# Two-layer transformer trunk with attention and recurrent mixers, final RMS norm

A Trainium2 kernel in raw Bass, and a series of changes to it. Each change is traced through the code, then its result is given.

The kernel walks a list of phases, each a set of chunks, 512 columns wide except the 24-column gates, whose weights arrive in slots of a four-deep ring. The scalar engine rounds each slot into `w_hi`, the vector engine forms the remainder `w_lo`, and TensorE accumulates three products per k-tile into banks of `ps`, raising `w_used` per slot. The scalar and vector engines evacuate finished chunks, and the norms of `h` go through `ssq`, `rstd` and the semaphores `ssq_ready`, `ms_ready` and `rms_ready`. The last four slots of the last chunk of `ple1` are multiplied in two passes over the token halves, so that `after` can gate, normalise and store one half while the other is still being multiplied. Order between engines, and between dependent instructions of the scalar, vector or Pool engine, comes from explicit semaphore waits.

## The inputs

The reference program's inputs, by name, type and shape:

~~~text
x: float32 [1, 256, 2048]
p: float32 [2, 1, 256, 256]
g_mix: float32 [2, 2048]
g_ffn: float32 [2, 2048]
g_ple: float32 [2, 2048]
g_final: float32 [2048]
w_in_attn: float32 [1, 2048, 5656]
cmp_pe_k: float32 [1, 32, 128]
cmp_w1_k: float32 [1, 32, 128, 128]
cmp_w2_k: float32 [1, 128, 128]
cmp_pe_v: float32 [1, 32, 128]
cmp_w1_v: float32 [1, 32, 128, 128]
cmp_w2_v: float32 [1, 128, 128]
diff_lq1: float32 [1, 64]
diff_lk1: float32 [1, 64]
diff_lq2: float32 [1, 64]
diff_lk2: float32 [1, 64]
diff_subln: float32 [1, 8, 128]
w_out_attn: float32 [1, 2048, 2048]
w_in_rec: float32 [1, 2048, 4096]
conv_w: float32 [1, 4, 2048]
conv_b: float32 [1, 2048]
lru_wa: float32 [1, 8, 256, 256]
lru_ba: float32 [1, 2048]
lru_wx: float32 [1, 8, 256, 256]
lru_bx: float32 [1, 2048]
lru_lambda: float32 [1, 2048]
w_out_rec: float32 [1, 2048, 2048]
w_ffn_gate: float32 [2, 2048, 5632]
w_ffn_up: float32 [2, 2048, 5632]
w_ffn_down: float32 [2, 5632, 2048]
w_ple_proj: float32 [2, 256, 2048]
w_ple_gate: float32 [2, 2048, 2048]
~~~

## The kernel

This version passes the check below. Parts that the changes do not touch are left out, as marked.

~~~python
from contextlib import ExitStack
import math
import numpy as np
import concourse.bass as bass
from concourse import mybir
F32 = mybir.dt.float32
F32R = mybir.dt.float32r
BF16 = mybir.dt.bfloat16
ALU = mybir.AluOpType
ACT = mybir.ActivationFunctionType
AX_X = mybir.AxisListType.X
P = 128
NT = 2
S = NT * P
D = 2048
KD = D // P
DFF = 5632
KF = DFF // P
CW = 512
EPS = 1e-6
PLE = 256
NRING = 4
HEADS = 8
KVG = 4
HD = 128
NCMP = 15
CSTR = 16
DQK = 64
Q_A, KV_A, G_A = 0, 1024, 2560
Q_B, K_B, V_B = 2584, 3608, 4632
NGATE = 24
NEG = -1e30
BIGF = 3e38
LAM_INIT = 0.8 - 0.6 * math.exp(-0.3 * 0)
LRU_C = 8.0
NBLK = 8
XPAD = 260
START_BANKS = (4, 2)
FINAL = ((("v", 0, 1024), ("v", 1024, 2048)),
         (("v", 0, 512), ("a", 1280, 1664), ("v", 512, 1280), ("a", 1664, 2048)))
WARM_UP = (8, 5)
PERIOD = 256
class Kind:
    def __init__(self, name, evac, banks=0, split=False, moved=0):
        self.name, self.evac, self.banks, self.split = name, evac, banks, split
        self.moved = moved
class Phase:
    def __init__(self, name, pairs, slots, kinds, src, cols, weight, first_turn=None, loop=False,
                 gain=None, dst=None, norm=None, stat=None):
        self.name, self.pairs, self.slots, self.kinds = name, pairs, slots, kinds
        self.src, self.cols, self.weight, self.loop = src, cols, weight, loop
        self.first_turn = first_turn
        self.gain, self.dst = gain, dst
        self.norm = norm
        self.stat = stat
def build_phases():
    resid = Kind("resid", "v", 2, True, moved=3)
    ph = []
    def attn(name, kinds, cols, first=False, slots=(8, 8)):
        ph.append(Phase(name, 1, slots, kinds, "B", cols, ("w_in_attn", "w_in_attn"),
                        first_turn=first, norm=0))
# ... lines 62 to 69 left out
    for layer in range(2):
# ... lines 71 to 84 left out
        last = layer == 1
        ple = Kind("ple", "v", 0 if last else 2, True, moved=0 if last else 3)
        ph.append(Phase(f"ple{layer}", 2, (9, 9), (ple, ple), "A",
                        (0, CW), (f"w_ple_gate{layer}",) * 2, first_turn=True,
                        gain=None if last else 1, dst=None if last else "B", norm=2 + 3 * layer,
# ... lines 90 to 108 left out
def slot_no(p, i, r, j):
    return i * p.per_slot + (p.slot0 + r * p.slots[0] + j)
def chunk_end(p, i, r):
    return slot_no(p, i, r, p.slots[r])
def evac_no(p, i, r):
    e = p.kinds[r].evac
    before = sum(k.evac == e for k in p.kinds[:r])
    return e, i * p.per_v[e] + (p.v0[e] + before + 1)
def is_moved(p, i, r):
    k = p.kinds[r]
    return k.moved > 0 if p.loop else 2 * i + r < k.moved
def banks_of(p, i, r):
    return 0 if is_moved(p, i, r) else p.kinds[r].banks
def chunks_before(p, i, r):
    return [] if p.loop else [divmod(c, 2) for c in range(2 * i + r)]
def turn_no(p, i, r):
    return p.turn0 + sum(banks_of(p, *c) for c in chunks_before(p, i, r))
def hi_no(p, i, r):
    return p.hi0 + sum(banks_of(p, *c) for c in chunks_before(p, i, r) if p.kinds[c[1]].split)
def moves_before(p, i, r):
    return i + p.move0 if p.loop else p.move0 + min(2 * i + r, p.kinds[r].moved)
def move_no(p, i, r):
    return moves_before(p, i, r) + 1
def two_before(p, i, r):
    if isinstance(i, int) and i == 0:
        return (p.before, p.before.pairs - 1, r) if p.before else None
    return (p, i - 1, r)
def slot_shape(p, r, j):
    if is_proj(p, j):
        return 0, 2, 0, CW
    if p.slots[r] == 4:
        return 4 * j, 4, 0, NGATE
    return 2 * j, 2, 0, CW
def is_last(p, i, r):
    return p.name == "ple1" and isinstance(i, int) and (i, r) == (1, 1)
def is_proj(p, j):
    return p.slots[0] == 9 and j == 8
def ring_place(t, j):
    return (t if isinstance(t, int) else j) % NRING
def bank_of_ktile(p, j):
    k0, nk, _, _ = slot_shape(p, 0, j)
    return (k0 + nk - 1) // 2
AT_SOFTPLUS, AT_LAM = 10, 12
AT_GATES = 28
AT_CZ, AT_Z, AT_W2, AT_CSCORE = 31, (32, 36), 41, 42
AT_CT = 45
AT_UNIT = [t for t in range(49, 76) if (t + 2) % 8 != 7] + [*range(81, 89)]
AT_VALUE = (85, 92)
AT_NORM = (90, 94)
AT_OUT = {91: (0,), 92: (1,), 93: (2,), 96: (3,)}
AT_GATE = 20
AT_EXP, AT_SQRT, AT_SCAN = 26, 28, 30
AT_PROD = {44: 0, 52: 1, 60: 2, 67: 3}
AT_SPLIT = {59: 0, 61: 1, 63: 2, 67: 3}
def unit_at(t, lag):
    return AT_UNIT.index(t - lag) if t - lag in AT_UNIT else None
def trunk(nc, x, p, g_mix, g_ffn, g_ple, g_final, w_in_attn, cmp_pe_k, cmp_w1_k, cmp_w2_k,
# ... lines 166 to 171 left out
    with ctx:
        base = (nc.sbuf_base + 63) // 64 * 64
        size = nc.sbuf_usable_end - 64 - base
        ctx.enter_context(nc.sbuf_tensor("slab", [P, size - 64], mybir.dt.uint8))
        top = [base]
        def at(name, shape, dt, offset):
            return nc.alloc_sbuf_tensor_at(name, [P, *shape], dt, offset=offset)
        def put(name, shape, dt=F32):
            n = int(np.prod(shape)) * (2 if dt == BF16 else 4)
            t = at(name, shape, dt, top[0])
            top[0] += (n + 31) // 32 * 32
            return t
# ... lines 184 to 194 left out
        vecT = put("vecT", [3, P])
        ident = put("ident", [P])
        maskd = put("maskd", [3, P])
        maskc = put("maskc", [NT, 16])
# ... lines 199 to 202 left out
        rstd = put("rstd", [7, NT])
        tiny = put("tiny", [16])
        nmax = put("nmax", [2, NT])
        esum = put("esum", [2, NT])
# ... lines 207 to 216 left out
        X = {"A": (at("xa_hi", [KD, S], F32R, a_off), at("xa_lo", [KD, S], F32R, a_off + KD * S * 4)),
# ... lines 218 to 253 left out
        ps = ctx.enter_context(nc.psum_tensor("ps", [P, 8, CW], F32))
        TP, EX = 4, 6
        def sem(name):
            return ctx.enter_context(nc.semaphore(name))
# ... lines 258 to 260 left out
        raw_in = [sem(f"raw_in{s}") for s in range(NRING)]
        hi_ready, lo_ready, w_used = sem("hi_ready"), sem("lo_ready"), sem("w_used")
        evac = {"v": sem("evac_v"), "a": sem("evac_a")}
        turned, turn_hi, turn_used = sem("turned"), sem("turn_hi"), sem("turn_used")
# ... lines 265 to 297 left out
        W = {"w_in_attn": w_in_attn[0], "w_out_attn": w_out_attn[0], "w_in_rec": w_in_rec[0],
# ... lines 299 to 305 left out
        W = {k: v.rearrange("(k p) n -> p k n", p=P) for k, v in W.items()}
        GAIN = {0: 0, 1: 16, 3: 48, 4: 64, 5: 80}
        def gain_ap(g, k):
            return vecT[:, 0, k + 16 * g:k + 16 * g + 1]
# ... lines 310 to 322 left out
        def run(eng, run_chunk, after):
            for q, step in walk(run_chunk, after):
                with eng.Fori(1, q.pairs) as i:
                    step(q, i, 0, (q, i - 1, 1))
                    step(q, i, 1, (q, i, 0))
        sgT = sg[:].rearrange("p m c -> p (m c)").rearrange("p (k t) -> p k t", k=4)
        def tiles_of(t, c):
            return t[:, slice(4 * c, 4 * c + 4) if isinstance(c, int) else bass.ds(4 * c, 4), :]
        def column(q, i, r):
            return i if q.loop else 2 * i + r
        def finished_at(q, i, r, j, prev):
            c = None
            if j == 0 and prev and prev[0].slots[prev[2]] <= 9:
                c = two_before(q, i, r)
            elif j == 8 and q.slots[r] > 9:
                c = prev
            return c if c is not None and is_moved(*c) else None
        block = ctx.enter_context(nc.Block())
        @block.sync
        def _(sp):
# ... lines 343 to 366 left out
            def run_chunk(q, i, r, prev):
# ... lines 368 to 389 left out
                if q.name == "xb" and i == 0 and r == 1:
                    sp.wait_ge(w_used, q.slot0)
                    for n, w in enumerate((lru_wa, lru_wx)):
                        sp.dma_start(lru_w[:, n], w[0].rearrange("b (k p) e -> p b k e", p=P)
                                     ).then_inc(lru_in, 16)
                if q.name == "ple1" and i == 0 and r == 1:
                    sp.wait_ge(w_used, q.slot0)
                    sp.dma_start(gf[:], g_final.partition_broadcast(P)).then_inc(gf_in, 16)
            def after(prev):
                parts, done = 0, {"v": 0, "a": 0}
                for m in range(NT):
                    for e, c0, c1 in FINAL[m]:
                        parts, done[e] = parts + 1, done[e] + 1
                        sp.wait_ge(fin_ready[e], done[e])
                        sp.dma_start(out[0].rearrange("(m p) d -> p m d", p=P)[:, m, c0:c1], fin[:, m, c0:c1]
                                     ).then_inc(stored, 16)
                sp.wait_ge(stored, 16 * parts)
            run(sp, run_chunk, after)
        @block.gpsimd
        def _(pool):
            n = 0
            def step(ins):
                nonlocal n
                n += 1
                ins.then_inc(pool_step, 1)
                pool.wait_ge(pool_step, n)
            step(nc.gpsimd.memset(ident[:], 0.0))
            nc.gpsimd.affine_select(out=ident[:], in_=ident[:], compare_op=ALU.not_equal, fill=1.0,
                                    base=0, pattern=[[-1, P]], channel_multiplier=1).then_inc(ident_ready, 1)
            nc.gpsimd.memset(vrow[:], 0.0).then_inc(vrow_clear, 1)
            step(nc.gpsimd.memset(maskd[:], 0.0))
            step(nc.gpsimd.memset(maskc[:], 0.0))
            step(nc.gpsimd.memset(validc[:], 1.0))
            for b in (0, 2):
                step(nc.gpsimd.affine_select(out=maskd[:, b], in_=maskd[:, b], compare_op=ALU.is_ge,
                                             fill=NEG, base=0, pattern=[[-1, P]], channel_multiplier=1))
            for t, fill in ((maskc, NEG), (validc, 0.0)):
                for m in range(NT):
                    step(nc.gpsimd.affine_select(out=t[:, m], in_=t[:, m], compare_op=ALU.is_ge,
                                                 fill=fill, base=m * P - (2 * CSTR - 1),
                                                 pattern=[[-CSTR, 16]], channel_multiplier=1))
            nc.gpsimd.memset(tiny[:], 0.0).then_inc(consts, 1)
        @block.scalar
        def _(act):
            def split_slot(q, i, r, j):
                t = slot_no(q, i, r, j)
                s = ring_place(t, j)
                _, nk, _, w = slot_shape(q, r, j)
                n = nk * w
                act.wait_ge(raw_in[s], dma_no(t, s))
                if not (isinstance(t, int) and t < NRING):
                    act.wait_ge(w_used, t - (NRING - 1))
                nc.scalar.activation(w_hi[:, s, 0:n], raw[:, s, 0:n], ACT.Copy).then_inc(hi_ready, 1)
            def evacuate(q, i, r):
                kind = q.kinds[r].name
                if q.kinds[r].evac != "a" and kind != "ple":
                    return
                if not is_last(q, i, r):
                    act.wait_ge(w_used, chunk_end(q, i, r) - (kind == "ple"))
                act.wait_ge(rstd_ready, q.norm + 1)
                for m in range(NT):
                    acc = ps[:, 2 * r + m, :]
                    rs = rstd[:, q.norm, m:m + 1]
                    if kind == "gate":
                        if m == 0 and not (isinstance(i, int) and i == 0):
                            act.wait_ge(tiles_ready, move_no(q, i - 1, 1))
                        elif m == 0:
                            act.wait_ge(tiles_ready, q.move0)
                        ins = nc.scalar.activation(sg[:, m], acc, ACT.Silu, scale=rs)
                    elif kind == "ple":
                        if m == 0 and 2 * i + r > 0:
                            act.wait_ge(evac["v"], evac_no(q, i, r)[1] - 1)
                        if m == 0:
                            act.wait_ge(tiles_ready, moves_before(q, i, r))
                        ins = nc.scalar.activation(sg[:, m], acc, ACT.Sigmoid, scale=rs)
                    else:
                        if m == 0:
                            act.wait_ge(turned, turn_no(q, i, r))
                        ins = nc.scalar.activation(stage[:, m], acc, ACT.Copy if kind == "qk" else
                                                   ACT.Gelu_apprx_tanh, scale=rs)
                ins.then_inc(sg_ready if kind == "ple" else evac["a"], 1)
            def turn_split(dst, k0, t0, gain, bank=4, banks=(0, 1)):
                for b in banks:
                    act.wait_ge(turned, t0 + (b + 1))
                    for f in range(2):
                        o = dst[0][:, k0 + 2 * b + f, :] if isinstance(k0, int) else \
                            dst[0][:, bass.ds(k0 + (2 * b + f), 1), :]
                        src = ps[:, bank + b, f * S:(f + 1) * S]
                        if gain is None:
                            ins = nc.scalar.activation(o, src, ACT.Copy)
                        else:
                            ins = nc.scalar.activation(o, src, ACT.Copy, scale=gain(k0 + 2 * b + f))
                    ins.then_inc(turn_hi, 1)
            def round_tiles(q, i, r):
                c = column(q, i, r)
                hi = X[q.dst][0]
                act.wait_ge(tiles_turned, move_no(q, i, r))
                if q.gain is None:
                    ins = nc.scalar.activation(tiles_of(hi, c), sgT, ACT.Copy)
                else:
                    for k in range(4):
                        ins = nc.scalar.activation(hi[:, 4 * c + k], sgT[:, k], ACT.Copy,
                                                   scale=gain_ap(q.gain, 4 * c + k))
                ins.then_inc(tiles_hi, 1)
            def squares(stat, c, wait=None):
                for m in range(NT):
                    if wait:
                        act.wait_ge(*wait[m])
                    n = (4 * stat + c) * NT + m
                    if n:
                        act.wait_ge(ssq_ready, n)
                    nc.scalar.activation(junk[:], h[:, m, c * CW:(c + 1) * CW], ACT.Square,
                                         accum_out=ssq[:, stat, m, c:c + 1]).then_inc(ssq_ready, 1)
            def root(stat):
                act.wait_ge(ms_ready, stat + 1)
                nc.scalar.activation(rstd[:, stat], rstd[:, stat], ACT.Sqrt).then_inc(rms_ready, 1)
            def aftermath(q, i, r):
                k = q.kinds[r]
                col = column(q, i, r)
                if k.split and banks_of(q, i, r):
                    g = (lambda kt: gain_ap(q.gain, kt)) if q.gain is not None else None
                    turn_split(X[q.dst], 4 * col, turn_no(q, i, r), g)
                if q.stat is not None:
                    done = evac["v"], evac_no(q, i, r)[1]
                    first = (ple_half, 4 * (q.name == "ple1") + col + 1) if k.name == "ple" else done
                    squares(q.stat, col, (first, done))
                    if col == 3:
                        root(q.stat)
            def run_chunk(q, i, r, prev):
                if not prev:
                    return
                in_attention = q.norm == 0 or q.name == "out0"
                for j in range(q.slots[r]):
                    if j == 7 and in_attention:
                        aftermath(*prev)
                    if in_attention:
                        attention(slot_no(q, i, r, j) - NRING)
                    split_slot(q, i, r, j)
                    if (c := finished_at(q, i, r, j, prev)) is not None:
                        round_tiles(*c)
                    if j == 1 and prev[0].slots[prev[2]] == 4:
                        aftermath(*two_before(q, i, r))
                    if j == 7 and not in_attention:
                        aftermath(*prev)
                    if q.norm == 3 or q.name == "out1":
                        griffin(slot_no(q, i, r, j) - NRING - named["xb"].slot0)
                    if q.name == "qa" and j < 2:
                        for c in (2 * j, 2 * j + 1):
                            act.wait_ge(x_in[c], 16)
                            squares(0, c)
                    if q.name == "qa" and j == 2:
                        root(0)
                    if j == 3:
                        evacuate(*prev)
                    if q.name == "ffn0" and isinstance(i, int) and r == 0 and j == 1:
                        act.wait_ge(p_turned, 1)
                        for layer in range(2):
                            ins = nc.scalar.activation(
                                pT_hi[:, layer], ps[:, EX + layer, :].rearrange("p (k t) -> p k t", k=2), ACT.Copy)
                        ins.then_inc(p_hi, 1)
            def after(prev):
                q, i, r = prev
                for m in range(NT):
                    acc, rs = ps[:, 2 * r + m, :], rstd[:, q.norm, m:m + 1]
                    if m:
                        nc.scalar.activation(tiny[:, 12:13], ident[:, 0:1], ACT.Sigmoid)
                        act.wait_ge(w_used, chunk_end(q, i, r) - 1)
                    else:
                        act.wait_ge(last_gate, 1)
                        act.wait_ge(evac["v"], evac_no(q, i, r)[1] - 1)
                    nc.scalar.activation(sg[:, m], acc, ACT.Sigmoid, scale=rs).then_inc(sg_ready, 1)
                    nc.scalar.activation(tiny[:, 13 + m:14 + m], ident[:, 0:1], ACT.Sqrt)
                    if m:
                        act.wait_ge(evac["v"], evac_no(q, i, r)[1])
                    else:
                        act.wait_ge(ple_half, 8)
                    act.wait_ge(ssq_ready, 4 * NT * (q.stat + 1) - NT + m)
                    nc.scalar.activation(junk[:], h[:, m, 3 * CW:4 * CW], ACT.Square,
                                         accum_out=ssq[:, q.stat, m, 3:4]).then_inc(ssq_ready, 1)
                    act.wait_ge(ms_ready, q.stat + 1 + m)
                    nc.scalar.activation(rstd[:, q.stat, m:m + 1], rstd[:, q.stat, m:m + 1], ACT.Sqrt
                                         ).then_inc(rms_ready, 1)
                for m in range(NT):
                    for e, c0, c1 in FINAL[m]:
                        if e == "a":
                            act.wait_ge(fin_part, 4 + m)
                            act.wait_ge(rstd_ready, q.stat + 1 + m)
                            nc.scalar.activation(fin[:, m, c0:c1], fin[:, m, c0:c1], ACT.Copy,
                                                 scale=rstd[:, q.stat, m:m + 1]).then_inc(fin_ready["a"], 1)
            def attention(t):
                if t == AT_SOFTPLUS:
                    act.wait_ge(sp_arg, 1)
                    nc.scalar.activation(sp_t[:, 1], sp_t[:, 0], ACT.Exp, scale=-1.0).then_inc(sp_exp, 1)
                if t == AT_LAM:
                    act.wait_ge(lam_dots, 1)
                    nc.scalar.activation(tiny[:, 2:4], tiny[:, 0:2], ACT.Exp).then_inc(lam_exps, 1)
                if t == AT_GATES:
                    act.wait_ge(turn_used, turn_no(named["gkvc"], 0, 1))
                    nc.scalar.activation(gates_sb[:], gates_sb[:], ACT.Sigmoid).then_inc(gates_ready, 1)
                if t - 3 in AT_Z:
                    kind = AT_Z.index(t - 3)
                    act.wait_ge(z_done, kind + 1)
                    nc.scalar.activation(gz[:, kind, 0:2 * NCMP], ps[:, EX + kind, 0:2 * NCMP],
                                         ACT.Gelu_apprx_tanh).then_inc(gelu_done, 1)
                if t == AT_CSCORE + 1:
                    act.wait_ge(c_shift, 1)
                    nc.scalar.activation(sc_s[:, :, 0:NCMP], sc_s[:, :, 0:NCMP], ACT.Exp, scale=HD ** -0.5
                                         ).then_inc(c_exp, 1)
                if AT_CT <= t < AT_CT + 4:
                    b = t - AT_CT
                    act.wait_ge(c_T, b + 1)
                    if b >= 2:
                        act.wait_ge(c_pv, b - 1)
                    nc.scalar.activation(pc_T[0:NCMP, b % 2],
                                         ps[0:NCMP, EX, :].rearrange("p (a t) -> p a t", a=4),
                                         ACT.Copy).then_inc(c_Tr, 1)
                if (u := unit_at(t, 2)) is not None:
                    act.wait_ge(pT_made, u + 1)
# ... lines 608 to 632 left out
                if t in AT_NORM:
                    g = AT_NORM.index(t)
                    act.wait_ge(b_ms, g + 1)
                    r4 = rstdb[:, :, 4 * g:4 * g + 4]
                    nc.scalar.activation(r4, r4, ACT.Sqrt).then_inc(b_rms, 1)
                for c in AT_OUT.get(t, ()):
                    turn_split(X["B"], 4 * c, named["out0"].turn0 - 8 + 2 * c,
                               lambda kt: gcol[:, kt:kt + 1])
            def griffin(t):
                n, off = divmod(t - AT_GATE, 4)
                if off == 0 and 0 <= n < NBLK:
# ... lines 644 to 646 left out
                    for g in range(2):
                        for e in range(2):
                            f = 2 * n + e
                            o = xbT[:, f, 0:S] if g == 0 else i_t[:, n % 2, e]
                            ins = nc.scalar.activation(o, ps[:, EX + g, e * S:(e + 1) * S],
                                                       ACT.Sigmoid, bias=vecT[:, 1, 80 + 16 * g + f:81 + 16 * g + f])
                    ins.then_inc(r_sig, 1)
                g, off = divmod(t - AT_EXP, 8)
# ... lines 655 to 662 left out
                if off == 0 and 0 <= g < 4:
                    act.wait_ge(r_m, g + 1)
                    nc.scalar.activation(xbT[:, 4 * g:4 * g + 4, 0:S], th[:, 4 * g:4 * g + 4], ACT.Sqrt
                                         ).then_inc(r_sqrt, 1)
                if t in AT_SPLIT:
                    g = AT_SPLIT[t]
                    act.wait_ge(r_h, g + 1)
                    act.wait_ge(w_used, named["out1"].slot0 - 8 + 2 * g + 2)
                    nc.scalar.activation(X["B"][0][:, 4 * g:4 * g + 4], xc[:, 4 * g:4 * g + 4], ACT.Copy
                                         ).then_inc(r_hi, 1)
            act.dma_start(gmix[0:32], g_mix.rearrange("a (k p) -> (a k) p", p=P)).then_inc(gmix_in, 16)
            act.wait_ge(ident_ready, 1)
            nc.scalar.activation(junk[:, 0:1], ident[:, 0:1], ACT.Copy)
            act.wait_ge(vec_ready, 1)
            for c in range(4):
# ... lines 678 to 682 left out
        def _(dve):
            steps = 0
            def step(ins):
                nonlocal steps
                steps += 1
                ins.then_inc(dve_step, 1)
                dve.wait_ge(dve_step, steps)
            def split_slot(q, i, r, j):
                t = slot_no(q, i, r, j)
                s = ring_place(t, j)
                _, nk, _, w = slot_shape(q, r, j)
                n = nk * w
                dve.wait_ge(hi_ready, t + 1)
                nc.vector.tensor_tensor(w_lo[:, s, 0:n], raw[:, s, 0:n], w_hi[:, s, 0:n].bitcast(F32),
                                        ALU.subtract).then_inc(lo_ready, 1)
            def evacuate(q, i, r):
                k = q.kinds[r]
                kind = k.name
                if k.evac != "v":
                    return
                dve.wait_ge(w_used, chunk_end(q, i, r))
                if kind in ("gates", "kvc", "kvs", "kvw", "xb") or kind == "up" and isinstance(i, int):
                    dve.wait_ge(turned, turn_no(q, i, r))
                if q.norm is not None and kind != "ple":
                    dve.wait_ge(rstd_ready, q.norm + 1)
                if kind == "gates":
# ... lines 709 to 711 left out
                if kind == "up":
                    dve.wait_ge(evac["a"], evac_no(q, i, 0)[1])
                if kind == "ple":
                    dve.wait_ge(sg_ready, 4 * (q.name == "ple1") + 2 * i + r + 1)
                for m in range(NT):
                    acc = ps[:, 2 * r + m, :]
                    rs = rstd[:, q.norm, m:m + 1] if q.norm is not None else None
                    if kind == "resid":
                        o = h[:, m, (2 * i + r) * CW:(2 * i + r + 1) * CW]
                        ins = nc.vector.tensor_tensor(o, acc, o, ALU.add)
                    elif kind == "ple":
                        c = 2 * i + r
                        nc.vector.tensor_tensor(stage[:, m], ps[:, EX + m, :], sg[:, m], ALU.mult
# ... lines 725 to 759 left out
            def turn_tiles(q, i, r, c):
                dve.wait_ge(evac["v"], evac_no(q, i, r)[1])
                col = column(q, i, r)
                rows = stage[:] if q.loop else h[:, :, col * CW:(col + 1) * CW]
                src = rows.rearrange("p m (k d) -> p k m d", k=4)[:, :, :, 32 * c:32 * c + 32]
                dst = sgT[32 * c:32 * c + 32].rearrange("p k (m t) -> p k m t", m=NT)
                for a in range(4):
                    ins = nc.vector.transpose(dst[:, :, :, 32 * a:32 * a + 32], src[32 * a:32 * a + 32])
                if c == 3:
                    ins.then_inc(tiles_turned, 1)
# ... lines 770 to 781 left out
            def mean_square(stat):
                dve.wait_ge(ssq_ready, 4 * NT * (stat + 1))
                step(nc.vector.tensor_reduce(rstd[:, stat], ssq[:, stat], AX_X, ALU.add))
                nc.vector.tensor_scalar(rstd[:, stat], rstd[:, stat], 1.0 / D, EPS, ALU.mult, ALU.add
                                        ).then_inc(ms_ready, 1)
                dve.wait_ge(rms_ready, stat + 1)
                nc.vector.reciprocal(rstd[:, stat], rstd[:, stat]).then_inc(rstd_ready, 1)
                dve.wait_ge(rstd_ready, stat + 1)
# ... lines 790 to 869 left out
            def after(prev):
# ... lines 871 to 873 left out
                for m in range(NT):
                    if m:
                        dve.wait_ge(w_used, chunk_end(q, i, r))
                    else:
                        dve.wait_ge(last_half, 1)
# ... lines 879 to 902 left out
            def final_gain(c):
                cols = slice(c * CW, (c + 1) * CW)
                if c == 0:
                    dve.wait_ge(gf_in, 16)
                dve.wait_ge(evac["v"], evac_no(named["ple1"], c // 2, c % 2)[1])
                for m in range(NT):
                    ins = nc.vector.tensor_tensor(fin[:, m, cols], h[:, m, cols], gf[:, cols], ALU.mult)
                ins.then_inc(fin_part, 1)
            g3 = gates_sb[:, :, :].rearrange("p m (a b) -> p m a b", b=3)
            def softplus_argument():
                lam = vecT[:, 1, 112:128]
                step(nc.vector.tensor_scalar(sp_t[:, 2], lam, -1.0, None, ALU.mult))
                nc.vector.tensor_tensor(sp_t[:, 0], sp_t[:, 2], lam, ALU.max).then_inc(sp_arg, 1)
# ... lines 916 to 931 left out
            def lambda_dots():
                dve.wait_ge(lam_in_sem, 64)
                for n in range(2):
                    step(nc.vector.tensor_tensor_reduce(
                        out=lam_in[:, 2 * n], in0=lam_in[:, 2 * n], in1=lam_in[:, 2 * n + 1], scale=1.0,
                        scalar=0.0, op0=ALU.mult, op1=ALU.add, accum_out=tiny[:, n:n + 1]))
                nc.vector.tensor_copy(tiny[:, 8:9], tiny[:, 0:1]).then_inc(lam_dots, 1)
            def lambda_value():
                dve.wait_ge(lam_exps, 1)
                step(nc.vector.tensor_tensor(tiny[:, 4:5], tiny[:, 3:4], tiny[:, 2:3], ALU.subtract))
                step(nc.vector.tensor_scalar(tiny[:, 5:6], tiny[:, 4:5], -LAM_INIT, None, ALU.add))
                step(nc.vector.memset(gcol[:, 0:HEADS], 1.0))
                step(nc.vector.tensor_scalar(gcol[:, HEADS:KD], vecT[:, 0, 96:104], 1.0 - LAM_INIT, None,
                                             ALU.mult))
# ... lines 946 to 967 left out
            def compressed_weights():
                dve.wait_ge(c_exp, 1)
                step(nc.vector.tensor_reduce(csum[:, 1], sc_s[:, :, 0:NCMP], AX_X, ALU.add))
                for m in range(NT):
                    ins = nc.vector.tensor_tensor(
                        sc_s[:, 8 * m:8 * m + 8, 0:NCMP], sc_s[:, 8 * m:8 * m + 8, 0:NCMP],
                        validc[:, m, 0:NCMP].unsqueeze(1).to_broadcast([P, HEADS, NCMP]), ALU.mult)
                ins.then_inc(c_prob, 1)
                step(nc.vector.reciprocal(csum[:, 2], csum[:, 1]))
            def compressed_gate():
                dve.wait_ge(gates_ready, 1)
                for m in range(NT):
                    step(nc.vector.tensor_tensor(csum[:, 3, 8 * m:8 * m + 8], csum[:, 2, 8 * m:8 * m + 8],
                                                 g3[:, m, :, 0], ALU.mult))
# ... lines 982 to 1002 left out
            def weights_unit(u):
# ... lines 1004 to 1012 left out
                n = c0.stop
                step(nc.vector.tensor_scalar(prob2[:, 0:n], prob[:, b, c1], coef[:, c4, 1:2], tiny[:, 5:6],
                                             ALU.mult, ALU.mult))
                nc.vector.scalar_tensor_tensor(out=prob[:, b, c0], in0=prob[:, b, c0], scalar=coef[:, c4, 0:1],
# ... lines 1017 to 1141 left out
        def _(pe):
            units_turned = 0
            banks_turned = 0
            def warm_up(n):
                for _ in range(n):
                    nc.tensor.matmul(ps[:, 1, 0:P], ident[:], ident[:], start=True, stop=True)
            def transpose4(src, t0, tiles=4, first=None):
                if units_turned:
                    pe.wait_ge(pT_ready, units_turned)
                for f in range(tiles):
# ... lines 1152 to 1155 left out
                    elif f % 2 == 0:
                        pe.wait_ge(turn_used, t0 + (b - 1))
                    for m in range(NT):
                        bank = (t0 + b) % 2 if isinstance(t0, int) else b
                        o = ps[:, (TP + bank) if first is None else (first + b), (f % 2) * S + m * P:(f % 2) * S + (m + 1) * P]
                        ins = nc.tensor.transpose(o, src(m, f), ident[:])
                    if f % 2 == 1:
                        ins.then_inc(turned, 1)
            def multiply_slot(q, i, r, j, rows=range(NT)):
                t = slot_no(q, i, r, j)
                s = ring_place(t, j)
                k0, nk, c0, w = slot_shape(q, r, j)
                pe.wait_ge(lo_ready, t + 1)
                if j == 0:
                    pre = two_before(q, i, r)
                    if pre:
                        e, n = evac_no(*pre)
                        pe.wait_ge(evac[e], n)
                ple_p = is_proj(q, j)
                if ple_p:
                    pe.wait_ge(p_ready, 1)
                    if 2 * i + r:
                        pe.wait_ge(evac["v"], evac_no(q, i, r)[1] - 1)
                    layer = int(q.name[3])
                    xh, xl = pT_hi[:, layer], pT_lo[:, layer]
                else:
                    xh, xl = X[q.src]
                if q.first_turn and isinstance(i, int) and i == 0 and r == 0 and not ple_p:
                    if q.name == "out1":
                        pe.wait_ge(r_lo, j // 2 + 1)
                    elif q.before and (c := maker(q.before, (2 * j + 1) // 4)) and is_moved(*c):
                        pe.wait_ge(tiles_ready, move_no(*c))
                    elif q.before and q.name != "out0":
                        pe.wait_ge(turn_used, turn_no(*c) + j % 2 + 1)
                    else:
                        pe.wait_ge(turn_used, src_turn0(q) + bank_of_ktile(q, j) + 1)
                nkt = 2 if ple_p else (KF if q.src == "H" else KD)
                if q.kinds[r].name == "gates":
                    o = ps[0:NGATE, 2 * r, 0:S]
                    for k in range(k0, k0 + nk):
                        wk = slice((k - k0) * w, (k - k0 + 1) * w)
                        nc.tensor.matmul(o, w_hi[:, s, wk], xh[:, k], start=(k == 0), stop=False)
                        nc.tensor.matmul(o, w_lo[:, s, wk], xh[:, k], start=False, stop=False)
                        ins = nc.tensor.matmul(o, w_hi[:, s, wk], xl[:, k], start=False, stop=(k == nkt - 1))
                    ins.then_inc(w_used, 1)
                    return
                for m in rows:
                    o = ps[:, EX + m if ple_p else 2 * r + m, c0:c0 + w]
                    for k in range(k0, k0 + nk):
                        tok = slice(m * P, (m + 1) * P)
                        wk = slice((k - k0) * w, (k - k0 + 1) * w)
                        nc.tensor.matmul(o, xh[:, k, tok], w_hi[:, s, wk], start=(k == 0), stop=False)
                        nc.tensor.matmul(o, xh[:, k, tok], w_lo[:, s, wk], start=False, stop=False)
                        ins = nc.tensor.matmul(o, xl[:, k, tok], w_hi[:, s, wk], start=False,
                                               stop=(k == nkt - 1))
                if NT - 1 in rows:
                    ins.then_inc(w_used, 1)
                elif j == q.slots[r] - 2:
                    ins.then_inc(last_gate, 1)
                elif j == q.slots[r] - 1:
                    ins.then_inc(last_half, 1)
            def turn(q, i, r):
                nonlocal banks_turned
                k = q.kinds[r]
                if not banks_of(q, i, r):
                    return
                e, n = evac_no(q, i, r)
                pe.wait_ge(evac[e], n)
                t0 = turn_no(q, i, r)
                banks_turned = t0 + k.banks
                if k.name == "gates":
                    for m in range(NT):
                        pe.wait_ge(turn_used, t0 + m - 1)
                        nc.tensor.transpose(ps[:, TP + (t0 + m) % 2, 0:NGATE], stage[0:NGATE, 0, m * P:(m + 1) * P],
                                            ident[0:NGATE, 0:NGATE]).then_inc(turned, 1)
                elif k.name in ("resid", "ple"):
                    c = 2 * i + r
                    transpose4(lambda m, f: h[:, m, c * CW + f * P:c * CW + (f + 1) * P], t0)
                else:
                    transpose4(lambda m, f: stage[:, m, f * P:(f + 1) * P], t0, tiles=2 * k.banks)
            def run_chunk(q, i, r, prev):
                late = range(q.slots[r] - NRING, q.slots[r]) if is_last(q, i, r) else ()
                for m in range(NT if late else 0):
                    for j in range(late[0]) if m == 0 else ():
                        multiply_slot(q, i, r, j)
                    for j in late:
                        multiply_slot(q, i, r, j, (m,))
                for j in () if late else range(0 if prev else 6, q.slots[r]):
                    multiply_slot(q, i, r, j)
                    if prev and j == 3:
                        turn(*prev)
                    if q.norm == 0 or q.name == "out0":
                        attention(slot_no(q, i, r, j))
                    if q.norm == 3 or q.name == "out1":
                        griffin(slot_no(q, i, r, j) - named["xb"].slot0)
                    if q.name == "out0" and i == 1 and r == 1 and j == 5:
                        pe.wait_ge(p_in, 32)
                        pe.wait_ge(o_done, 24)
                        for layer in range(2):
                            for k in range(2):
                                for m in range(NT):
                                    ins = nc.tensor.transpose(
                                        ps[:, EX + layer, k * S + m * P:k * S + (m + 1) * P],
                                        p_tok[:, layer, m, k * P:(k + 1) * P], ident[:])
                        ins.then_inc(p_turned, 1)
            def after(prev):
                turn(*prev)
# ... lines 1263 to 1271 left out
            def compress_out():
                pe.wait_ge(w2_in, 32)
                pe.wait_ge(gelu_done, 2)
                nc.tensor.matmul(ps[:, EX, 0:2 * NCMP], w2[:, 0], gz[:, 0, 0:2 * NCMP], start=True, stop=True)
                for g in range(2):
                    ins = nc.tensor.matmul(ps[0:NCMP, EX, S + g * HD:S + (g + 1) * HD],
                                           gz[:, 1, g * NCMP:(g + 1) * NCMP], w2[:, 1], start=True, stop=True)
                ins.then_inc(w2_done, 1)
            def compressed_scores(m):
                pe.wait_ge(kv_cmp, 1)
                for hd in range(HEADS):
                    mh = HEADS * m + hd
                    ins = nc.tensor.matmul(ps[:, EX + 1, 16 * mh:16 * mh + NCMP], qaT[:, hd, m * P:(m + 1) * P],
                                           kcT[:, hd // KVG, 0:NCMP], start=True, stop=True)
                if m == NT - 1:
                    ins.then_inc(c_scored, 1)
            def compressed_turn(b):
                pe.wait_ge(c_prob, 1)
                if b:
                    pe.wait_ge(c_Tr, b)
                for a in range(4):
                    ins = nc.tensor.matmul(ps[0:NCMP, EX, a * P:(a + 1) * P], sc_s[:, 4 * b + a, 0:NCMP],
                                           ident[:], start=True, stop=True)
                ins.then_inc(c_T, 1)
            def compressed_value(b):
# ... lines 1297 to 1304 left out
            def score_unit(u, part):
# ... lines 1306 to 1315 left out
                for n, cols in enumerate(unit_parts(u)):
# ... lines 1317 to 1321 left out
                    else:
                        rows = slice(DQK * n, DQK * (n + 1))
                        q_t, k_t = qbT[rows, (u - 16) // NT], kbT[rows, (u - 16) // NT]
                    ins = nc.tensor.matmul(ps[:, EX, cols], q_t[:, m * P:(m + 1) * P], k_t[:, 0:(m + 1) * P],
                                           start=True, stop=True)
                ins.then_inc(scored if part else map0_scored, 1)
            def turn_unit(u):
# ... lines 1329 to 1334 left out
                for b in range(3 if u < 16 else u % NT + 1):
                    ins = nc.tensor.transpose(ps[:, TP + u % 2, b * P:(b + 1) * P],
                                              prob[:, u % 2, b * P:(b + 1) * P], ident[:])
                ins.then_inc(pT_made, 1)
            def value_unit(v):
# ... lines 1340 to 1408 left out
            pe.wait_ge(gmix_in, 16)
            nc.tensor.transpose(ps[:, EX, 0:32], gmix[0:32], ident[0:32, 0:32]).then_inc(vec_turned, 1)
            warm_up(WARM_UP[0])
            for c in range(4):
# ... lines 1413 to 1420 left out
            for a in range(3):
                ins = nc.tensor.transpose(ps[:, EX + 1, a * P:(a + 1) * P], vrow[:, a], ident[:])
            ins.then_inc(vec_turned, 1)
            run(pe, run_chunk, after)
def unit_parts(u):
    if u < 16:
        return slice(0, P), slice(P, 3 * P)
    n = P * (u % NT + 1)
    return slice(0, n), slice(n, 2 * n)
def heads_at(t):
    if AT_VALUE[0] <= t < AT_VALUE[0] + 4:
        return ((0, (t - AT_VALUE[0],)),)
    if AT_VALUE[1] <= t < AT_VALUE[1] + 2:
        h0 = 4 + 2 * (t - AT_VALUE[1])
        return ((1, (h0, h0 + 1)),)
    return ()
def dma_no(t, s):
    return (t - s) * (16 // NRING) + 16
def src_turn0(q):
    return 0 if q.name == "qa" else q.turn0 - 8
def maker(p, c):
    return (p, c, 1) if p.loop else (p, *divmod(c, 2))
_INS = ["x", "p", "g_mix", "g_ffn", "g_ple", "g_final", "w_in_attn", "cmp_pe_k", "cmp_w1_k", "cmp_w2_k",
# ... lines 1444 to 1446 left out
_OUTS = [((1, 256, 2048), "float32")]
def kernel(**inputs):
# ... lines 1449 to 1454 left out
    for name in _INS:
        a = _np.ascontiguousarray(inputs[name])
        arrays[f"in_{name}_dram"] = a
        args.append(nc.dram_tensor(f"in_{name}_dram", a.shape, _mybir.dt.from_np(a.dtype), kind="ExternalInput").ap())
    for i, (shape, dtype) in enumerate(_OUTS):
        dt = _mybir.dt.from_np(_np.dtype(dtype))
        args.append(nc.dram_tensor(f"out_{i}_dram", shape, dt, kind="ExternalOutput").ap())
# ... lines 1462 to 1466 left out
~~~

## The check

Each version is built for the chip and then run in the instruction-level simulator with its race detector on. The run must end, and the outputs must be finite and agree with the reference within bounds. A version can fail by a data race (a PSUM bank conflict among them), a semaphore race, a deadlock, NaN or inf, wrong values, a read of memory that it has not written, or a refusal by the build. The simulator fills memory that was never written with NaN and refuses most reads of bytes that still belong to an earlier tile.

## Change 1, to the kernel above

~~~diff
--- before.py
+++ after.py
@@ -552,13 +552,13 @@
                 for m in range(NT):
                     acc, rs = ps[:, 2 * r + m, :], rstd[:, q.norm, m:m + 1]
                     if m:
-                        nc.scalar.activation(tiny[:, 12:13], ident[:, 0:1], ACT.Sigmoid)
+                        nc.scalar.activation(tiny[:, 13:14], ident[:, 0:1], ACT.Sigmoid)
                         act.wait_ge(w_used, chunk_end(q, i, r) - 1)
                     else:
                         act.wait_ge(last_gate, 1)
                         act.wait_ge(evac["v"], evac_no(q, i, r)[1] - 1)
                     nc.scalar.activation(sg[:, m], acc, ACT.Sigmoid, scale=rs).then_inc(sg_ready, 1)
-                    nc.scalar.activation(tiny[:, 13 + m:14 + m], ident[:, 0:1], ACT.Sqrt)
+                    nc.scalar.activation(tiny[:, 13:14], ident[:, 0:1], ACT.Sqrt)
                     if m:
                         act.wait_ge(evac["v"], evac_no(q, i, r)[1])
                     else:
~~~

In the scalar engine's `after`, the table-warming `Sigmoid` and both table-warming `Sqrt` activations now all write `tiny[:, 13:14]`, instead of columns 12, 13 and 14. Two things are to be checked: whether no instruction needs what columns 12 to 14 of `tiny` held before, and whether every two successive writes of `tiny[:, 13:14]` are ordered by a wait that covers the earlier one's completion.

The printed lines that read `tiny` take columns 0 to 5, as in `tiny[:, 0:2]` and `tiny[:, 5:6]`. The stored result is formed from `h`, `gf` and `rstd`. The contents of columns 12 to 14 do not decide this change.

Three instructions in `after` now write column 13. Behind the `Sqrt` for `m` = 0, in ScalarE's strict FIFO queue, stands the `Square` that raises `ssq_ready`, and the wait on `ms_ready`, for the mean square that needs that `Square`'s sum, follows it. The `Sigmoid` for `m` = 1 comes after that wait, so this first pair is covered.

That `Sigmoid` carries no increment. Between it and the second `Sqrt` stand `act.wait_ge(w_used, chunk_end(q, i, r) - 1)`, which TensorE raises for a weight slot, and the `Sigmoid` into `sg[:, m]`, whose `sg_ready` the scalar engine does not await here. So nothing awaited there reports the earlier `Sigmoid`. Two writes of `tiny[:, 13:14]` are therefore unordered, which the race detector refuses. On a chip the column is a by-product of table warming, and the output would be unharmed.

Verdict: it fails with a data race.

Result: the version failed with a data race.

~~~text
RaceCondition: Single-core race (core 0)
WRITE(tiny_67) without proper synchronization with prior op WRITE(tiny_67) which is Activation instruction #1297, but this WRITE is only synchronized with Activation instructions through #1295.
Prior Instruction I-3940 : ACT Activation out=[dt.float32@tiny_67_set+13:[[16, 128], [1, 1]]] in=[dt.float32@ident_59_set:[[128, 128], [1, 1]], 0, 1, 0] func=ActivationFunctionType.Sigmoid 
Current Instruction I-3943 : ACT Activation out=[dt.float32@tiny_67_set+13:[[16, 128], [1, 1]]] in=[dt.float32@ident_59_set:[[128, 128], [1, 1]], 0, 1, 0] func=ActivationFunctionType.Sqrt 
~~~

## Change 2, to the kernel above

~~~diff
--- before.py
+++ after.py
@@ -558,7 +558,7 @@
                         act.wait_ge(last_gate, 1)
                         act.wait_ge(evac["v"], evac_no(q, i, r)[1] - 1)
                     nc.scalar.activation(sg[:, m], acc, ACT.Sigmoid, scale=rs).then_inc(sg_ready, 1)
-                    nc.scalar.activation(tiny[:, 13 + m:14 + m], ident[:, 0:1], ACT.Sqrt)
+                    nc.scalar.activation(tiny[:, 13:14], ident[:, 0:1], ACT.Sqrt)
                     if m:
                         act.wait_ge(evac["v"], evac_no(q, i, r)[1])
                     else:
~~~

In the scalar engine's `after`, the table-warming `Sqrt` now writes `tiny[:, 13:14]` for both values of `m`, instead of column 13 and then column 14. Two things are to be checked: whether the first `Sqrt` write of that column is complete, by a semaphore chain, before the second begins, and whether no instruction depends on column 13 or 14 of `tiny`.

For `m` = 0 the `Sqrt` into column 13 is followed by a `Square` that writes `ssq[:, q.stat, m, 3:4]` and raises `ssq_ready`, then by `act.wait_ge(ms_ready, q.stat + 1 + m)`, then by the in-place `Sqrt` of `rstd`. That operand is a mean over 2048 columns, and the `Square` supplies the last 512. The kernel above passes with the race detector on, so the `ms_ready` wait already places the reduction, and the `Square` it consumes, before the in-place `Sqrt`. The Trainium skill's page "PSUM — Partial Sum Buffer" gives ScalarE's queue as strict FIFO, so the `Square`'s increment covers the warming `Sqrt` ahead of it. The second write of column 13 is issued after that wait, and the `Sigmoid` between them writes column 12. The two writes are ordered.

Both write the square root of `ident[:, 0:1]`, so column 13 holds the same value as before. Column 14 keeps the 0.0 of `nc.gpsimd.memset(tiny[:], 0.0)`. Printed lines read `tiny` in columns 0 to 5, and `fin` comes from `h`, `gf` and `rstd`. Neither column reaches the output.

Verdict: it passes the check.

Result: the version passed the check.

## Change 3, to the kernel above

~~~diff
--- before.py
+++ after.py
@@ -552,7 +552,7 @@
                 for m in range(NT):
                     acc, rs = ps[:, 2 * r + m, :], rstd[:, q.norm, m:m + 1]
                     if m:
-                        nc.scalar.activation(tiny[:, 12:13], ident[:, 0:1], ACT.Sigmoid)
+                        nc.scalar.activation(tiny[:, 13:14], ident[:, 0:1], ACT.Sigmoid)
                         act.wait_ge(w_used, chunk_end(q, i, r) - 1)
                     else:
                         act.wait_ge(last_gate, 1)
~~~

In the scalar engine's `after`, the table-warming `Sigmoid` issued for `m` equal to 1 now writes `tiny[:, 13:14]` instead of `tiny[:, 12:13]`. Two things are to be checked: whether no instruction reads column 12 or 13 of `tiny` for its value, and whether the `Sqrt` that writes column 13 for `m` equal to 0 is ordered before this `Sigmoid` by the waits on `ssq_ready` and `ms_ready`.

Printed lines read `tiny` in columns 0 to 5: the lambda dots, their exponentials, and `tiny[:, 5:6]` as a scalar operand. After the change column 12 keeps the 0.0 of the Pool engine's `memset`, and column 13 ends with a sigmoid of `ident[:, 0:1]` instead of its square root. The output is `fin`, built from `h`, `gf` and `rstd`, so neither value enters it.

Column 13 has two writers in `after`: the `Sqrt` for `m` = 0 and the `Sigmoid` for `m` = 1. The warming `Sqrt` for `m` = 1 writes `13 + m`, column 14. After the first `Sqrt`, the scalar engine waits for `ssq_ready` at 8 * `q.stat` + 6, and its `Square` raises the count to 8 * `q.stat` + 7. The mean square guarded by `act.wait_ge(ms_ready, q.stat + 1 + m)` includes that `Square`'s sum; the kernel above is race-free, so this wait follows the `Square`. ScalarE's queue is strict FIFO (the Trainium skill, "PSUM — Partial Sum Buffer"), so the `Sqrt` ahead of the `Square` is complete too. The `Sigmoid` stands behind this wait, and the writes are ordered.

Verdict: it passes the check.

Result: the version passed the check.
